# A change to a kernel

A Trainium2 kernel in raw Bass. Each change is traced through the code before it is run; then its result is given, and at the end why.

## The inputs

From the reference program:

~~~python
D_MODEL = 1024
BATCH = 1
SEQ = 512
DEPTH = 1
A_HEADS = 8
A_HEAD_DIM = 64
A_WIDTH = A_HEADS * A_HEAD_DIM
MOBA_BLOCK = 256
MOBA_TOPK = 3
MOBA_QCHUNK = 32
ROPE_THETA = 10000.0
B_HEADS = 4
B_HEAD_DIM = 128
B_WIDTH = B_HEADS * B_HEAD_DIM
MLSTM_CHUNK = 64
CONV_WIDTH = 4
D_FF = ((8 * D_MODEL + 3 * 256 - 1) // (3 * 256)) * 256
NORM_EPS = 1e-6
IN_SIZES = [A_WIDTH, A_WIDTH, A_WIDTH,
            2 * B_WIDTH,
            B_WIDTH, B_WIDTH,
            B_HEADS, B_HEADS,
            D_MODEL, D_MODEL]
IN_WIDTH = sum(IN_SIZES)
IN_SPLITS = [int(s) for s in np.cumsum(IN_SIZES)[:-1]]
CHUNK = 64
QBLK = 128
A_QBLK = CHUNK
HEAD_DIM = 64
A_DIM = A_HEADS * HEAD_DIM
IDX_HEADS = 8
IDX_DIM = 64
TOPK_MAX = 256
B_HEADS_2 = 8
B_DIM = B_HEADS_2 * HEAD_DIM
C_HEADS = 4
C_HEAD_DIM = 128
C_DIM = C_HEADS * C_HEAD_DIM
N_MEM = 256
N_BRANCH = 3
D_FF_2 = ((8 * D_MODEL // 3 + 255) // 256) * 256
REL_BUCKETS = 32
REL_MAX_DIST = 128
EPS = 1e-6
N_IN = sum(SPLIT_SIZES)
def setup_inputs(seed=0):
    out = dict(first_inputs(seed))
    for name, value in second_inputs(seed + 1).items():
        if name != "x":
            out[name + "_2"] = value
    return out
def setup_inputs(seed=0):
    import zlib
    import numpy as np
    out = dict(_drawn_inputs(seed))
    spreads = {}
    factors = {'b_igate': 64.0,
     'mlstm_norm_g': 3.429,
     'b_gate_2': 8.0,
     'g_mem_2': 8.0,
     'g_mix_post_2': 3.449,
     'g_ffn_pre_2': 3.342,
     'g_ffn_post_2': 16.196,
     'rel_bias_2': 4.226}
    for name, (base, spread) in spreads.items():
        noise = np.random.default_rng([zlib.crc32(name.encode()), seed]).standard_normal(out[name].shape)
        drawn = base * np.exp(spread * noise) if base else spread * noise
        out[name] = __import__('jax').numpy.asarray(drawn.astype(out[name].dtype))
    for name, factor in factors.items():
        out[name] = (out[name] * factor).astype(out[name].dtype)
    return out
~~~

## The kernel

This version passes the check below. Parts that the changes do not touch are left out, as marked.

~~~python
from contextlib import ExitStack, contextmanager
import numpy as np
import concourse.bass as bass
from concourse import mybir
from concourse.alu_op_type import AluOpType as ALU
F32 = mybir.dt.float32
F32R = mybir.dt.float32r
BF16 = mybir.dt.bfloat16
ACT = mybir.ActivationFunctionType
AX = mybir.AxisListType
P = 128
T = 512
QT = T // P
DM = 1024
KT = DM // P
# ... lines 16 to 18 left out
NHA, DA = 8, 64
# ... lines 20 to 27 left out
R = 3
AHEAD = R - 1
STAGES = [
    ("mk", 4), ("mv", 4), ("gif", 1), ("qkb", 8), ("vb", 4), ("ob", 4), ("va", 4), ("qa", 4), ("ka", 4),
    ("merge1", 24), ("out1", 8), ("ffn1", 44), ("down1a", 11), ("down1b", 11),
    ("iq", 4), ("ikw", 1), ("cq", 4), ("bv", 4), ("bq", 4), ("bk", 4), ("av", 4), ("aq", 4), ("ak", 4),
    ("merge2", 36), ("out2", 8), ("ffn2", 44), ("down2a", 11), ("down2b", 11),
]
FIRST = {}
# ... lines 37 to 40 left out
VEC = {}
_c = 0
for _name, _n in [("mem", KT), ("mix", KT), ("ffn", KT), ("fin", KT), ("mix2", KT), ("post2", KT), ("ffn2", KT),
                  ("fpost2", KT), ("bg", 3 * KT), ("conv", 4 * KT), ("mg", NHB), ("bi", 1), ("bf", 1)]:
    VEC[_name] = _c
    _c += _n
NVEC = _c
# ... lines 48 to 55 left out
class Tally:
    def __init__(self, eng, sem):
        self.eng, self.sem, self.base, self.local = eng, sem, 0, 0
    def value(self):
        return self.base + self.local
# ... lines 61 to 63 left out
    def step(self, ins):
        self.mark(ins)
        self.eng.wait_ge(self.sem, self.value())
# ... lines 67 to 69 left out
def repeat(eng, n, body):
    starts = [t.value() for t, _ in body]
    with eng.Fori(0, n) as i:
        for (t, per), s in zip(body, starts):
            t.base, t.local = i * per + s, 0
        yield i
    for (t, per), s in zip(body, starts):
        assert t.local == per, (t.sem, t.local, per)
        t.base, t.local = s + n * per, 0
def build(nc, stream, xT, memT, vecs, tabs, relb, outT):
    with ExitStack() as ctx, ExitStack() as work:
# ... lines 81 to 92 left out
        w_hi = fixed("w_hi", [P, R, DM], F32R)
        w_lo = fixed("w_lo", [P, R, DM], F32R)
# ... lines 95 to 104 left out
        vec = fixed("vec", [P, NVEC], F32)
# ... lines 106 to 114 left out
        before = kept[:, TAB["before"]:TAB["before"] + P]
# ... lines 116 to 118 left out
        tmp = [ar(f"tmp{i}", [P, T], F32, 98 + 2 * i) for i in range(6)]
# ... lines 120 to 131 left out
        sob = ar("sob", [P, 4, T], F32, 48)
        m1_hi = ar("m1_hi", [P, KT, T], F32R, 56)
        m1_lo = ar("m1_lo", [P, KT, T], F32R, 72)
# ... lines 135 to 164 left out
        bias = ar("bias", [P, NHA, T], F32, 82)
        st = [ar(f"st{i}", [P, T], F32, 64 + 2 * i) for i in range(4)]
        m2_hi = ar("m2_hi", [P, KT, T], F32R, 82)
        m2_lo = ar("m2_lo", [P, KT, T], F32R, 64)
# ... lines 169 to 175 left out
        ps = ctx.enter_context(nc.psum_tensor("ps", [P, 8, T], F32))
# ... lines 177 to 181 left out
        w_used = sem("w_used")
        bank_free = [sem(f"bank_free{b}") for b in range(8)]
        loads = {n: sem(f"ld_{n}") for n in ("x", "mem", "vec", "kept", "masks", "rope", "bias_in", "g1", "g2", "bias", "ikdup")}
        dve_step = sem("dve_step")
        act_step = sem("act_step")
# ... lines 187 to 189 left out
        def named(n):
            if n not in nsem:
                nsem[n] = sem(n)
            return nsem[n]
# ... lines 194 to 196 left out
        PER_NORM = {"sq": KT, "add": KT - 1, "acc": 1, "ms": 1, "rs": 1}
        def of_norm(name, kind, value):
            before_it = NORMS.index(name) * PER_NORM[kind] if kind in PER_NORM else SPLITS.index(name) * KT
            return named("norm_" + kind), before_it + value
# ... lines 201 to 207 left out
        def transposed_out(eng, own, name, steps, keys, s):
# ... lines 209 to 213 left out
            dst, src = tmp[2 + s % 2][:, 0:nk], ps[:, 4 + s % 2, 0:nk]
            if s % 2 == 0:
                own.step(eng.activation(dst, src, ACT.Copy))
            else:
                own.step(eng.tensor_copy(dst, src))
            eng.sem_inc(bank_free[4 + s % 2], 1)
            eng.sem_inc(named(f"{name}_pt{s % 2}"), 1)
        @block.sync
        def _(sp):
            sp.dma_start(mem_in[:], memT).then_inc(loads["mem"], 16)
            sp.dma_start(vec[:], vecs).then_inc(loads["vec"], 16)
# ... lines 225 to 235 left out
            with sp.Fori(1, UNITS // R) as i:
                for s in range(R):
                    sp.wait_ge(lo_ready, i * R + (s - R + 1))
                    sp.dma_start(w_raw[:, s], stream[bass.ds(i * R + s, 1)].rearrange("a p n -> (a p) n"))\
# ... lines 240 to 248 left out
        def _(pool):
            with pool.Fori(0, UNITS // R) as i:
                for s in range(R):
                    pool.wait_ge(hi_ready, i * R + (s + 1))
                    pool.tensor_tensor(w_lo[:, s], w_raw[:, s], w_hi[:, s].bitcast(F32), ALU.subtract)\
                        .then_inc(lo_ready, 1)
            for t in range(UNITS // R * R, UNITS):
                pool.wait_ge(hi_ready, t + 1)
                pool.tensor_tensor(w_lo[:, t % R], w_raw[:, t % R], w_hi[:, t % R].bitcast(F32), ALU.subtract)\
                    .then_inc(lo_ready, 1)
        @block.tensor
        def _(pe):
            uses = [Tally(pe, bank_free[b]) for b in range(8)]
            mine = Tally(pe, pe_step)
            def acquire(b):
                v = uses[b].value()
                if not (isinstance(v, int) and v == 0):
                    pe.wait_ge(bank_free[b], v)
                uses[b].use()
            def split_mm(out, wh, wl, xh, xl, start, stop):
                pe.matmul(out, wh, xh, start=start, stop=False)
                pe.matmul(out, wh, xl, start=False, stop=False)
                return pe.matmul(out, wl, xh, start=False, stop=stop)
            def tile_unit(t, slot, b, xh, xl, n=T, ready=None):
                pe.wait_ge(lo_ready, t + 1)
                acquire(b)
                for k in range(KT):
# ... lines 276 to 278 left out
                    m = split_mm(ps[:, b, 0:n], w_hi[:, slot, c], w_lo[:, slot, c], xh[:, k], xl[:, k],
                                 k == 0, k == KT - 1)
                m.then_inc(w_used, 1)
            def token_unit(t, j, banks, xh, xl, ready=None):
                pe.wait_ge(lo_ready, t + 1)
                for k2 in range(2):
                    for i, b in enumerate(banks):
                        if j == 0 and k2 == 0:
                            acquire(b)
                        k = 2 * j + k2
                        m = split_mm(ps[:, b, :], xh[:, k, i * P:i * P + P], xl[:, k, i * P:i * P + P],
                                     w_hi[:, t % R, k2 * T:k2 * T + T], w_lo[:, t % R, k2 * T:k2 * T + T],
                                     k == 0, k == KT - 1)
                m.then_inc(w_used, 1)
# ... lines 293 to 302 stand in the diff
                u = FIRST[name]
                for j in range(n):
                    tile_unit(u + j, (u + j) % R, j % 2, xh, xl, cols, ready if j == 0 else None)
            def tokens(name, banks, xh, xl):
                for j in range(4):
                    token_unit(FIRST[name] + j, j, banks, xh, xl)
            def tiles_loop(name, n, xh, xl, ready=None):
                u, turn = FIRST[name], 2 * R
                for j in range(turn):
                    tile_unit(u + j, (u + j) % R, j % 2, xh, xl, T, ready if j == 0 else None)
                turns = n // turn
                if turns > 1:
                    with repeat(pe, turns - 1, [(uses[0], turn // 2), (uses[1], turn // 2)]) as i:
                        for j in range(turn):
                            tile_unit(i * turn + (u + turn + j), (u + j) % R, j % 2, xh, xl)
                for j in range(turns * turn, n):
                    tile_unit(u + j, (u + j) % R, j % 2, xh, xl)
            def down(name, banks):
                u = FIRST[name]
                def unit(t, slot, xh, xl, first=False, last=False):
                    pe.wait_ge(lo_ready, t + 1)
                    for k2 in range(2):
                        for n, b in enumerate(banks):
                            if first and k2 == 0:
                                acquire(b)
                            c = slice(k2 * T + n * P, k2 * T + n * P + P)
                            m = split_mm(ps[:, b, :], w_hi[:, slot, c], w_lo[:, slot, c], xh(k2), xl(k2),
# ... lines 330 to 332 left out
                    m.then_inc(w_used, 1)
# ... lines 334 to 336 left out
                with pe.Fori(0, 3) as i:
                    for j in range(R):
                        def dyn(side, j=j):
                            return lambda k2: side[:, bass.ds(i * (2 * R) + (2 * (1 + j) + k2), 1)]\
# ... lines 341 to 343 left out
            def norm(name, n):
                acquire(2)
                pe.wait_ge(*of_norm(name, "acc", 1))
                pe.matmul(ps[:, 2, 0:n], ones, tmp_acc(name), start=True, stop=True).then_inc(named("norm_ms"), 1)
            def softmax_attention(name, steps, tile_of, head_q, head_k, keys, values, extra, out_of, opens, ready):
# ... lines 349 to 351 left out
                for i in range(n + 2):
                    if i < n:
                        h, t = steps[i]
                        b = 2 + i % 2
                        acquire(b)
# ... lines 357 to 359 left out
                        for j, (c0, c1, add) in enumerate(adds):
                            m = pe.matmul(ps[:, b, c0:c1], identb[:, :], add, start=False, stop=j == len(adds) - 1)
                        m.then_inc(named(name + "_s"), 1)
                    if 1 <= i <= n:
# ... lines 364 to 366 left out
                        acquire(b)
# ... lines 368 to 372 left out
                    if i >= 2:
                        s = i - 2
                        h, t = steps[s]
                        if opens(h, t):
                            acquire(out_of(h)[0])
# ... lines 378 to 397 left out
            acquire(4)
            acquire(5)
# ... lines 400 to 413 left out
            for j in range(9):
# ... lines 415 to 417 left out
                if j >= 1:
                    b = 6 + (j - 1) % 2
                    pe.wait_ge(named("rope_in"), j)
                    acquire(b)
# ... lines 422 to 424 left out
            acquire(2)
# ... lines 426 to 429 left out
            for h in range(NHB):
                acquire(7)
                pe.matmul(ps[:, 7, :], sel[:, h * P:h * P + P], rows[:, 5, :], start=True, stop=True)\
                  .then_inc(named("bc_negm"), 1)
                acquire(6)
                pe.matmul(ps[:, 6, :], sel[:, h * P:h * P + P], rows[:, 6, :], start=True, stop=True)\
                  .then_inc(named("bc_negmt"), 1)
                for i in range(QT + 1):
                    if i < QT:
                        b = 2 + i % 2
                        acquire(b)
                        if h == 0 and i == 0:
                            pe.wait_ge(named("qkb_done"), 8)
# ... lines 443 to 445 left out
                    if i >= 1:
                        j = i - 1
                        if j == 0:
                            acquire(4)
                            acquire(5)
# ... lines 451 to 453 left out
                        pe.matmul(ps[:, 5, j * P:T], ones, x, start=j == 0, stop=j == QT - 1)\
                          .then_inc(named("ml_nd"), 1)
                pe.wait_ge(named("ml_sq"), h + 1)
                acquire(6)
                pe.matmul(ps[:, 6, :], ones, tmp[1][:, :], start=True, stop=True).then_inc(named("ml_ms"), 1)
            softmax_attention(
                "moba", A_STEPS, None, hq(qa), hk(ka), KEYS, lambda h, kb: va[:, kb, h * DA:h * DA + DA],
                lambda t: [(t * P, t * P + P, maska[:, :])], pair_rows, lambda h, t: h % 2 == 0 and t == 0,
                [(consts, 3), (named("rope_done"), 8), (named("va_copied"), 4)])
# ... lines 463 to 469 stand in the diff
                        tile_unit(t, slot, (j % 3) % 2, u_hi, u_lo)
                    else:
                        up_unit(t, slot, *((ya_hi, ya_lo) if kind == "a" else (yb_hi, yb_lo)))
            tiles_loop("out1", 8, m1_hi, m1_lo, ready=named("m1_lo_done"))
            norm("n_ffn", T)
            tiles_loop("ffn1", 44, u_hi, u_lo, ready=("n_ffn", "lo"))
            pe.wait_ge(named("ffn1_a"), FT)
            down("down1a", [2, 3, 4, 5])
            down("down1b", [6, 7, 0, 1])
# ... lines 479 to 483 left out
            acquire(6)
# ... lines 485 to 490 left out
            for s, (t, h) in enumerate(I_STEPS):
                b = 2 + s % 4
                acquire(b)
# ... lines 494 to 513 left out
            for s in range(n + 2):
                if s < n:
                    h, i = B_STEPS[s]
                    b = 2 + s % 4
                    acquire(b)
# ... lines 519 to 535 left out
                if s >= 2:
# ... lines 537 to 539 left out
                    if h % 2 == 0 and i == QT - 1:
                        acquire(bo)
                        pe.matmul(ps[:, bo, :], zero_l[:, :], zero_r[:, :], start=True, stop=False,
                                  skip_group_check=True)
                    pe.wait_ge(named("sb_a"), j + 1)
                    pe.matmul(ps[p0:p1, bo, i * P:T], bv[:, i, h * DA:h * DA + DA], tmp[j % 2][:, 0:T - i * P],
                              start=False, stop=h % 2 == 1 and i == 0, skip_group_check=True)\
                      .then_inc(named("sb_av"), 1)
            softmax_attention(
                "dsa", A_STEPS, None, hq(aq), hk(ak), KEYS, lambda h, kb: av[:, kb, h * DA:h * DA + DA],
                lambda t: [(0, KEYS[t], pick[:, MOFF[t]:MOFF[t] + KEYS[t]])], pair_rows,
                lambda h, t: h % 2 == 0 and t == 0,
                [(named("aq_copied"), 4), (named("ak_copied"), 4), (named("av_copied"), 4), (named("picked"), 5)])
            pe.wait_ge(named("dsa_y"), 4)
# ... lines 554 to 560 stand in the diff
                        tile_unit(t, slot, (j % 3) % 2, u_hi, u_lo)
                    else:
                        up_unit(t, slot, *{"a": (y2a_hi, y2a_lo), "b": (y2b_hi, y2b_lo), "c": (y2c_hi, y2c_lo)}[kind])
            tiles_loop("out2", 8, m2_hi, m2_lo, ready=named("m2_lo_done"))
            norm("n_post2", T)
            norm("n_ffn2", T)
            tiles_loop("ffn2", 44, u_hi, u_lo, ready=("n_ffn2", "lo"))
            pe.wait_ge(named("ffn2_a"), FT)
            down("down2a", [2, 3, 4, 5])
            down("down2b", [6, 7, 0, 1])
            norm("n_fpost2", T)
        @block.scalar
        def _(act):
            own = Tally(act, act_step)
            def feed(t, slot, turn):
                act.wait_ge(landed[slot], 16 * turn + 16)
                if not (isinstance(t, int) and t < R):
                    act.wait_ge(w_used, t - (R - 1))
                act.activation(w_hi[:, slot], w_raw[:, slot], ACT.Copy).then_inc(hi_ready, 1)
# ... lines 580 to 589 left out
            def square(name, src, n, k):
                if k == 0:
                    own.step(act.activation(tmp[2][:, 0:n], src(k), ACT.Square))
                    act.sem_inc(named("norm_sq"), 1)
                else:
                    if k >= 3:
                        act.wait_ge(*of_norm(name, "add", k - 2))
                    act.activation(tmp[k % 2][:, 0:n], src(k), ACT.Square).then_inc(named("norm_sq"), 1)
            def root(name, n):
                act.wait_ge(*of_norm(name, "ms", 1))
                own.step(act.activation(tmp[3][:, 0:n], ps[:, 2, 0:n], ACT.Ln, scale=1.0 / DM, bias=small[:, 8:9]))
                act.sem_inc(bank_free[2], 1)
                act.activation(tmp[3][:, 0:n], tmp[3][:, 0:n], ACT.Exp, scale=-0.5).then_inc(named("norm_rs"), 1)
            def norm_hi(name, dst, n):
                for k in range(KT):
                    act.wait_ge(*of_norm(name, "u", k + 1))
                    act.activation(dst[:, k], tmp[4 + k % 2][:, 0:n], ACT.Copy).then_inc(named("norm_hi"), 1)
            def copies(name, n, dst, off=0, scale=1.0, cols=T, func=ACT.Copy):
                for j in range(n):
                    t = FIRST[name] + j
                    feed_after(t)
                    act.wait_ge(w_used, t + 1)
                    b = (j + off) % 2
                    own.step(act.activation(dst(j), ps[:, b, 0:cols], func, scale=scale))
                    act.sem_inc(bank_free[b], 1)
                    act.sem_inc(named(name + "_copied"), 1)
            def token_copies(name, banks, dst):
                for j in range(4):
                    feed_after(FIRST[name] + j)
                act.wait_ge(w_used, FIRST[name] + 4)
                for i, b in enumerate(banks):
                    own.step(act.activation(dst[:, i], ps[:, b, :], ACT.Copy))
                    act.sem_inc(bank_free[b], 1)
                    act.sem_inc(named(name + "_copied"), 1)
            def loop_turns(name, n, epilogue, per=2 * R):
                u, turns = FIRST[name], n // per
# ... lines 626 to 628 left out
                if turns > 1:
                    with repeat(act, turns - 1, body_of(per)) as i:
# ... lines 631 to 633 left out
                for j in range(turns * per, n):
# ... lines 635 to 639 left out
            def softmax_act(name, steps, keys, scale, src, opens_after, yhi):
                n = len(steps)
                for i in range(n + 3):
                    if i < n:
# ... lines 644 to 648 left out
                        own.step(act.activation(tmp[i % 2][:, 0:nk], src(i, nk), ACT.Exp, bias=small[:, i % 2:i % 2 + 1],
                                                scale=scale, accum_out=small[:, 2 + i % 2:3 + i % 2]))
                        if src is from_ps:
                            act.sem_inc(bank_free[2 + i % 2], 1)
                        act.sem_inc(named(name + "_p"), 1)
                    s = i - 1
                    if 0 <= s < n and s % 2 == 0:
                        transposed_out(act, own, name, steps, keys, s)
# ... lines 657 to 683 left out
            own.step(act.activation(gvals[:, 0:320], ps[0:NHA, 4, 0:320], ACT.Copy))
            act.sem_inc(bank_free[4], 1)
            own.step(act.activation(gvals[:, 320:640], ps[0:NHA, 5, 0:320], ACT.Copy))
            act.sem_inc(bank_free[5], 1)
# ... lines 688 to 692 left out
            act.wait_ge(loads["g1"], 16)
            act.dma_start(g_rep.rearrange("(p m) -> p m", p=P),
                          g_one.rearrange("(a m) -> a m", a=1).broadcast_to([P, NHA * 640])).then_inc(loads["g2"], 16)
            t = FIRST["gif"]
            feed_after(t)
            act.wait_ge(w_used, t + 1)
            own.step(act.activation(rows[:, 0, :], ps[0:4, 0, :], ACT.Copy))
            own.step(act.activation(rows[:, 1, :], ps[32:36, 0, :], ACT.Copy))
            act.sem_inc(bank_free[0], 1)
            act.sem_inc(named("rows_in"), 1)
# ... lines 703 to 733 stand in the diff
                                        scale=DA ** -0.5 if j < 4 else 1.0))
                act.sem_inc(bank_free[j % 2], 1)
                act.sem_inc(named("rope_in"), 1)
            act.wait_ge(named("acol_ps"), 1)
            own.step(act.activation(acol[:, :], ps[:, 2, 0:QT * NHB], ACT.Copy))
            act.sem_inc(bank_free[2], 1)
            act.sem_inc(named("acol_done"), 1)
            act.wait_ge(named("rope_done"), 8)
            for h in range(NHB):
# ... lines 743 to 745 left out
                own.step(act.activation(tmp[0][:, :], ps[:, 6, :], ACT.Exp))
                act.sem_inc(bank_free[6], 1)
                for i in range(QT):
                    act.wait_ge(named("ml_arg"), QT * h + i + 1)
                    n = T - i * P
                    act.activation(em[i % 2][:, 0:n], em[i % 2][:, 0:n], ACT.Exp).then_inc(named("ml_w"), 1)
# ... lines 752 to 754 left out
                own.step(act.activation(tmp[3][:, :], ps[:, 6, :], ACT.Ln, scale=1.0 / DB, bias=small[:, 8:9]))
                act.sem_inc(bank_free[6], 1)
                act.activation(tmp[3][:, :], tmp[3][:, :], ACT.Exp, scale=-0.5).then_inc(named("ml_rs"), 1)
# ... lines 758 to 761 left out
            def merge_act(name, kinds, with_bias, turns):
                u = FIRST[name]
                n = len(kinds)
                gates = kinds.count("g")
                gate_used, gate_made = named(name + "_gused"), named(name + "_ge")
                used = Tally(act, gate_used)
                with repeat(act, turns, [(own, gates), (used, gates)]) as i:
                    for j, kind in enumerate(kinds):
                        feed_loop(u, j, i, n)
                        if kind != "g":
                            continue
                        g = j % 3
                        act.wait_ge(w_used, i * n + (u + j + 1))
# ... lines 775 to 785 stand in the diff
                u = FIRST[name]
                for j in range(8):
                    feed_after(u + j)
                    act.wait_ge(named(name + "_done"), j + 1)
                    square(norm_name, src, T, j)
            out_act("out1", "n_ffn", lambda k: hT[:, k])
            root("n_ffn", T)
            norm_hi("n_ffn", u_hi, T)
            def ffn_act(name):
                used = Tally(act, named(name + "_a"))
                made = named(name + "_e")
                def epilogue(t, j):
                    if j % 2 == 0:
# ... lines 799 to 806 stand in the diff
                u = FIRST[name]
                feed_after(u)
                if u + 10 + AHEAD < UNITS:
                    with act.Fori(0, 3) as i:
                        for j in range(R):
                            feed_loop(u + 1, j, i, R)
                    feed_after(u + 10)
                else:
                    for j in range(1, 11):
# ... lines 816 to 829 left out
            act.dma_start(bias[:, :, :], bass.AP(g_rep.tensor, 127, [[NHA * 640 - 1, P], [640, NHA], [1, T]]))\
               .then_inc(loads["bias"], 16)
# ... lines 832 to 834 left out
            act.wait_ge(w_used, t + 1)
            own.step(act.activation(ik[0:64, :], ps[0:64, 0, :], ACT.Copy))
            act.dma_start(ik[64:128, :], ik[0:64, :]).then_inc(loads["ikdup"], 16)
            own.step(act.activation(iwt[:, :], ps[64:64 + NHA, 0, :], ACT.Copy))
            act.sem_inc(bank_free[0], 1)
# ... lines 840 to 842 left out
            own.step(act.activation(iws[:, :], ps[:, 6, 0:QT * NHA], ACT.Copy, scale=IW_SCALE))
            act.sem_inc(bank_free[6], 1)
            act.sem_inc(named("iws_done"), 1)
            for s, (t, h) in enumerate(I_STEPS):
# ... lines 847 to 849 left out
                own.step(act.activation(tmp[2 + s % 2][:, 0:KEYS[t]], ps[:, 2 + s % 4, 0:KEYS[t]], ACT.Relu,
                                        scale=DA ** -0.5))
                act.sem_inc(bank_free[2 + s % 4], 1)
# ... lines 853 to 855 left out
            copies("bq", 4, lambda j: bq[:, j, :], 1, scale=DA ** -0.5)
            copies("bk", 4, lambda j: bk[:, j, :], 1)
            token_copies("av", [2, 3, 4, 5], av)
            copies("aq", 4, lambda j: aq[:, j, :], 1, scale=DA ** -0.5)
# ... lines 860 to 863 left out
            for s in range(n + 2):
                if s < n:
# ... lines 866 to 868 left out
                    own.step(act.activation(st[0][:, 0:w], st[0][:, 0:w], ACT.Exp))
                    if s >= 1:
                        act.wait_ge(named("sb_sp"), s)
                    act.activation(st[1][:, 0:w], st[0][:, 0:w], ACT.Ln, bias=1.0).then_inc(named("sb_ln"), 1)
                if 1 <= s <= n:
# ... lines 874 to 879 left out
                    own.step(act.activation(tmp[j % 2][:, 0:w], ps[:, 2 + j % 4, 0:w], ACT.Exp))
                    act.sem_inc(bank_free[2 + j % 4], 1)
# ... lines 882 to 890 left out
            merge_act("merge2", "ggaggbggc", True, 4)
# ... lines 892 to 903 left out
        def _(dve):
            own = Tally(dve, dve_step)
            step = own.step
            def v(name, k):
                return vec[:, VEC[name] + k:VEC[name] + k + 1]
            def add_square(name, n, k):
# ... lines 910 to 912 left out
                step(dve.tensor_tensor(tmp[2][:, 0:n], tmp[2][:, 0:n], tmp[k % 2][:, 0:n], ALU.add))
# ... lines 914 to 916 left out
            def norm_split(name, gain, src, n, hi, lo):
                dve.wait_ge(*of_norm(name, "rs", 1))
                def low(k):
                    dve.wait_ge(*of_norm(name, "hi", k + 1))
                    step(dve.tensor_tensor(lo[:, k], tmp[4 + k % 2][:, 0:n], hi[:, k].bitcast(F32), ALU.subtract))
                    dve.sem_inc(named("norm_lo"), 1)
                for k in range(KT):
                    step(dve.scalar_tensor_tensor(out=tmp[4 + k % 2][:, 0:n], in0=src(k), scalar=v(gain, k),
                                                  in1=tmp[3][:, 0:n], op0=ALU.mult, op1=ALU.mult))
                    dve.sem_inc(named("norm_u"), 1)
# ... lines 927 to 935 stand in the diff
                for i in range(n + 4):
                    s = i - 2
                    if 0 <= s < n and s % 2 == 1:
                        transposed_out(dve, own, name, steps, keys, s)
                    if i < n:
                        h, t = steps[i]
                        nk = keys[t]
                        src = ps[:, 2 + i % 2, 0:nk]
                        dve.wait_ge(named(name + "_s"), i + 1)
                        if i >= 2:
                            dve.wait_ge(named(name + "_p"), i - 1)
                        if biased:
                            c = T - nk
                            step(dve.tensor_tensor(tmp[4 + i % 2][:, 0:nk], src, bias[:, h, c:T], ALU.add))
                            dve.sem_inc(bank_free[2 + i % 2], 1)
                            src = tmp[4 + i % 2][:, 0:nk]
                        step(dve.tensor_reduce(small[:, 4:5], src, AX.X, ALU.max))
                        nb.step(dve.tensor_scalar(small[:, i % 2:i % 2 + 1], small[:, 4:5], -scale, None, ALU.mult))
                    s = i - 1
                    if 0 <= s < n:
                        dve.wait_ge(named(name + "_p"), s + 1)
                        step(dve.reciprocal(small[:, 5:6], small[:, 2 + s % 2:3 + s % 2]))
                        if s >= 2:
                            dve.wait_ge(named(name + "_t"), s - 1)
                        step(dve.tensor_scalar(diag[:, s % 2, :], ident, small[:, 5:6], None, ALU.mult))
                        dve.sem_inc(named(name + "_diag"), 1)
                    s = i - 4
                    if s >= 0 and opens_after(*steps[s]) is not None:
# ... lines 964 to 966 left out
                        dve.sem_inc(bank_free[b], 1)
# ... lines 968 to 974 left out
            dve.wait_ge(loads["vec"], 16)
# ... lines 976 to 983 left out
            step(dve.tensor_scalar(rows[:, 0, :], rows[:, 0, :], vec[0:4, VEC["bi"]:VEC["bi"] + 1], None, ALU.add))
            step(dve.tensor_scalar(rows[:, 1, :], rows[:, 1, :], vec[0:4, VEC["bf"]:VEC["bf"] + 1], None, ALU.add))
            step(dve.scalar_tensor_tensor(out=rows[:, 2, :], in0=rows[:, 1, :], scalar=-1.0, in1=rows[:, 1, :],
                                          op0=ALU.mult, op1=ALU.min))
            dve.sem_inc(named("rows_abs"), 1)
            step(dve.memset(rows[:, 7, :], 1.0))
            def conv(j):
# ... lines 991 to 993 left out
                dve.wait_ge(w_used, t + 1)
                c = VEC["conv"] + 4 * j
                step(dve.tensor_scalar(y[:, :], ps[:, b, :], vec[:, c + 3:c + 4], None, ALU.mult))
                for back in (1, 2, 3):
                    step(dve.scalar_tensor_tensor(out=y[:, back:T], in0=ps[:, b, 0:T - back],
                                                  scalar=vec[:, c + 3 - back:c + 4 - back], in1=y[:, back:T],
                                                  op0=ALU.mult, op1=ALU.add))
                dve.sem_inc(bank_free[b], 1)
                dve.sem_inc(named("conv_y"), 1)
# ... lines 1003 to 1009 stand in the diff
                dve.sem_inc(named("qkb_done"), 1)
            conv(0)
            dve.wait_ge(named("rows_ln"), 1)
            step(dve.tensor_scalar(rows[:, 1, :], rows[:, 1, :], 0.0, None, ALU.min))
            step(dve.tensor_tensor(rows[:, 1, :], rows[:, 1, :], rows[:, 2, :], ALU.subtract))
            step(dve.tensor_tensor_scan(rows[:, 2, :], rows[:, 7, :], rows[:, 1, :], 0.0, ALU.mult, ALU.add))
            step(dve.tensor_tensor(rows[:, 3, :], rows[:, 0, :], rows[:, 2, :], ALU.subtract))
            step(dve.tensor_tensor_scan(rows[:, 4, :], rows[:, 3, :], rows[:, 3, :], 0.0, ALU.max, ALU.max))
            step(dve.tensor_scalar(rows[:, 5, :], rows[:, 4, :], -1.0, None, ALU.mult))
            step(dve.tensor_tensor(rows[:, 6, :], rows[:, 5, :], rows[:, 2, :], ALU.subtract))
            dve.sem_inc(named("rows_done"), 1)
            for j in range(1, 8):
# ... lines 1022 to 1031 stand in the diff
                dve.wait_ge(named("rope_in"), j + 1)
                step(dve.tensor_tensor(dst, tmp[j % 2][:, :], cos[:, :], ALU.mult))
                dve.wait_ge(named("rope_perm"), j + 1)
                step(dve.tensor_tensor(tmp[2][:, :], ps[:, 6 + j % 2, :], sin[:, :], ALU.mult))
                dve.sem_inc(bank_free[6 + j % 2], 1)
# ... lines 1037 to 1042 stand in the diff
                    n = T - i * P
                    step(dve.tensor_scalar(em[i % 2][:, 0:n], ps[:, 7, i * P:T],
                                           acol[:, NHB * i + h:NHB * i + h + 1], 0.0, ALU.add, ALU.min))
                    dve.sem_inc(named("ml_arg"), 1)
                arg(0)
                for i in range(QT):
                    if i + 1 < QT:
                        arg(i + 1)
                    else:
                        dve.sem_inc(bank_free[7], 1)
# ... lines 1053 to 1055 left out
                    step(dve.tensor_tensor(w[:, 0:P], w[:, 0:P], upto, ALU.mult))
# ... lines 1057 to 1059 left out
                    step(dve.tensor_tensor(em[2 + i % 2][:, 0:n], ps[:, 2 + i % 2, 0:n], w[:, 0:n], ALU.mult))
                    dve.sem_inc(bank_free[2 + i % 2], 1)
# ... lines 1062 to 1064 left out
                step(dve.scalar_tensor_tensor(out=tmp[1][:, :], in0=ps[:, 5, :], scalar=-1.0, in1=tmp[1][:, :],
                                              op0=ALU.mult, op1=ALU.max))
                dve.sem_inc(bank_free[5], 1)
                step(dve.reciprocal(tmp[1][:, :], tmp[1][:, :]))
                step(dve.tensor_tensor(tmp[2][:, :], ps[:, 4, :], tmp[1][:, :], ALU.mult))
                dve.sem_inc(bank_free[4], 1)
                dve.sem_inc(named("ml_h"), 1)
                dve.wait_ge(named("ml_rs"), h + 1)
                step(dve.scalar_tensor_tensor(out=tmp[4][:, :], in0=tmp[2][:, :], scalar=v("mg", h), in1=tmp[3][:, :],
                                              op0=ALU.mult, op1=ALU.mult))
                step(dve.tensor_tensor(tmp[2][:, :], tmp[4][:, :], sob[:, h, :], ALU.mult))
                dve.sem_inc(named("ml_y"), 1)
                dve.wait_ge(named("yb_hi"), h + 1)
# ... lines 1078 to 1110 stand in the diff
                        k = i * 2 + g
                        acc = tmp[2 + g][:, :].unsqueeze(1)
                        hi = m_hi[:, bass.ds(k, 1)]
                        step(dve.tensor_scalar(hi, acc, 1.0, None, ALU.mult))
# ... lines 1115 to 1121 stand in the diff
                dve.sem_inc(bank_free[j % 2], 1)
                dve.sem_inc(named("out1_done"), 1)
                if j >= 1:
                    add_square("n_ffn", T, j - 1)
            add_square("n_ffn", T, KT - 1)
            norm_split("n_ffn", "ffn", lambda k: hT[:, k], T, u_hi, u_lo)
            def ffn_dve(name):
                u, per = FIRST[name], 2 * R
                made = Tally(dve, named(name + "_e"))
                dve.sem_inc(named(name + "_eused"), 1)
# ... lines 1132 to 1142 stand in the diff
                    a = tmp[3][:, :].unsqueeze(1)
                    step(dve.tensor_scalar(a_hi[:, bass.ds(k, 1)], a, 1.0, None, ALU.mult))
# ... lines 1145 to 1151 stand in the diff
                    pair(u + 2 * j, j)
            def down_ready(name, n):
                if n < 3:
                    dve.wait_ge(named(name), n + 1)
                else:
                    dve.wait_ge(w_used, FIRST[name] + 11)
            ffn_dve("ffn1")
            for half, (name, banks) in enumerate((("down1a", [2, 3, 4, 5]), ("down1b", [6, 7, 0, 1]))):
                for n, b in enumerate(banks):
                    k = 4 * half + n
                    down_ready(name, n)
                    step(dve.tensor_tensor(hT[:, k], ps[:, b, :], hT[:, k], ALU.add))
                    dve.sem_inc(bank_free[b], 1)
# ... lines 1165 to 1169 left out
            for k in range(KT):
                step(dve.scalar_tensor_tensor(out=hT[:, k], in0=hT[:, k], scalar=v("fin", k), in1=tmp[3][:, :],
                                              op0=ALU.mult, op1=ALU.mult))
# ... lines 1173 to 1178 left out
            for s, (t, h) in enumerate(I_STEPS):
# ... lines 1180 to 1183 left out
                if h == 0:
                    step(dve.tensor_scalar(w, x, c, None, ALU.mult))
                else:
                    step(dve.scalar_tensor_tensor(out=w, in0=x, scalar=c, in1=w, op0=ALU.mult, op1=ALU.add))
# ... lines 1188 to 1191 left out
            for t in range(1, QT):
# ... lines 1193 to 1197 left out
                step(dve.tensor_scalar(pick[:, MOFF[t]:MOFF[t] + KEYS[t]], w, TAKEN, MASKED,
                                       ALU.not_equal, ALU.mult))
# ... lines 1200 to 1206 left out
            for s in range(n + 2):
                if s < n:
# ... lines 1209 to 1218 left out
                    step(dve.scalar_tensor_tensor(out=st[0][:, 0:w], in0=sp[:, 0:w], scalar=-2.0, in1=z,
                                                  op0=ALU.mult, op1=ALU.add))
                    dve.sem_inc(named("sb_abs"), 1)
                    dve.wait_ge(named("sb_ln"), s + 1)
                    step(dve.tensor_tensor(sp[:, 0:w], sp[:, 0:w], st[1][:, 0:w], ALU.add))
                    step(dve.tensor_tensor(sp[:, 0:P], sp[:, 0:P], before, ALU.mult))
                    dve.sem_inc(named("sb_sp"), 1)
                    if i > 0:
# ... lines 1227 to 1229 left out
                        if i < QT - 1:
                            step(dve.tensor_tensor(new[:, (i + 1) * P:T], old[:, (i + 1) * P:T], sp[:, P:w], ALU.add))
                        step(dve.tensor_copy(new[:, i * P:(i + 1) * P], sp[:, 0:P]))
                        dve.sem_inc(named("sb_acc"), 1)
                if s >= 2:
                    j = s - 2
                    h, i = B_STEPS[j]
                    if h % 2 == 1 and i == 0:
                        y = h // 2
                        dve.wait_ge(named("sb_yhi"), y + 1)
                        step(dve.tensor_tensor(y2b_lo[:, y], ps[:, pair_bank(h), :], y2b_hi[:, y].bitcast(F32),
                                               ALU.subtract))
                        dve.sem_inc(bank_free[pair_bank(h)], 1)
# ... lines 1243 to 1249 stand in the diff
                dve.sem_inc(bank_free[j % 2], 1)
                dve.sem_inc(named("out2_done"), 1)
                if j >= 1:
                    add_square("n_post2", T, j - 1)
            add_square("n_post2", T, KT - 1)
            def post(name, gain, src, signal):
                dve.wait_ge(*of_norm(name, "rs", 1))
                for k in range(KT):
                    step(dve.scalar_tensor_tensor(out=tmp[4][:, :], in0=src[:, k], scalar=v(gain, k), in1=tmp[3][:, :],
                                                  op0=ALU.mult, op1=ALU.mult))
                    step(dve.tensor_tensor(hT[:, k], hT[:, k], tmp[4][:, :], ALU.add))
# ... lines 1261 to 1267 left out
            for half, (name, banks) in enumerate((("down2a", [2, 3, 4, 5]), ("down2b", [6, 7, 0, 1]))):
                for n, b in enumerate(banks):
# ... lines 1270 to 1272 left out
                    dve.sem_inc(bank_free[b], 1)
# ... lines 1274 to 1287 left out
def turns_of(kinds, gates, ups):
# ... lines 1289 to 1293 left out
def weight_stream(a):
# ... lines 1295 to 1307 left out
    s = {
# ... lines 1309 to 1313 left out
        "merge1": turns_of(None, [k_tiles(cols(w1, 3592 + DM * b, DM)) for b in range(2)],
# ... lines 1315 to 1322 left out
        "merge2": turns_of(None, [k_tiles(cols(w2, 4168 + DM * b, DM)) for b in range(3)],
# ... lines 1324 to 1332 left out
def packed_vectors(a):
    rows = np.zeros((P, NVEC), np.float32)
    def put(name, x):
        rows[:x.shape[0], VEC[name]:VEC[name] + x.shape[1]] = x
    for name, key in (("mem", "g_mem_2"), ("mix", "norm_mix_g"), ("ffn", "norm_ffn_g"), ("mix2", "g_mix_pre_2"),
                      ("post2", "g_mix_post_2"), ("ffn2", "g_ffn_pre_2"), ("fpost2", "g_ffn_post_2"),
                      ("bg", "b_gate_2"), ("mg", "mlstm_norm_g")):
# ... lines 1340 to 1345 left out
def tables():
# ... lines 1347 to 1370 left out
    put("sel", np.repeat(np.eye(NHB, dtype=np.float32), P, 1))
# ... lines 1372 to 1399 left out
~~~

## The check

Each version is built for the chip and then run in the instruction-level simulator with its race detector on. The run must end, and the outputs must be finite and agree with the reference within bounds. A version can fail by a data race, a semaphore race, a deadlock, NaN or inf, wrong values, a read of memory that it has not written, or a refusal by the build. The simulator fills memory that was never written with NaN and refuses most reads of bytes that still belong to an earlier tile.

## Change 1, to the kernel above

~~~diff
--- before.py
+++ after.py
@@ -293,10 +293,10 @@
             def up_unit(t, slot, yh, yl):
                 pe.wait_ge(lo_ready, t + 1)
                 for n2 in range(2):
-                    acquire(n2)
+                    acquire(2 + n2)
                     for k in range(4):
                         c = slice((4 * n2 + k) * P, (4 * n2 + k + 1) * P)
-                        m = split_mm(ps[:, n2, :], w_hi[:, slot, c], w_lo[:, slot, c], yh[:, k], yl[:, k],
+                        m = split_mm(ps[:, 2 + n2, :], w_hi[:, slot, c], w_lo[:, slot, c], yh[:, k], yl[:, k],
                                      k == 0, k == 3)
                 m.then_inc(w_used, 1)
             def tiles(name, n, xh, xl, cols=T, ready=None):
@@ -463,7 +463,7 @@
             pe.wait_ge(named("moba_y"), 4)
             pe.wait_ge(named("yb_done"), 4)
             u = FIRST["merge1"]
-            with repeat(pe, 4, [(uses[0], 4), (uses[1], 4)]) as i:
+            with repeat(pe, 4, [(uses[b], 2) for b in range(4)]) as i:
                 for j, kind in enumerate("ggaggb"):
                     t, slot = i * 6 + (u + j), (u + j) % R
                     if kind == "g":
@@ -554,7 +554,7 @@
             pe.wait_ge(named("mem_y"), 4)
             pe.wait_ge(named("sb_y"), 4)
             u = FIRST["merge2"]
-            with repeat(pe, 4, [(uses[0], 6), (uses[1], 6)]) as i:
+            with repeat(pe, 4, [(uses[b], 3) for b in range(4)]) as i:
                 for j, kind in enumerate("ggaggbggc"):
                     t, slot = i * 9 + (u + j), (u + j) % R
                     if kind == "g":
@@ -703,31 +703,28 @@
             for j in range(8):
                 t = FIRST["qkb"] + j
                 feed_after(t)
-                if j == 1:
+                if j == 0:
                     act.wait_ge(named("rows_abs"), 1)
                     own.step(act.activation(rows[:, 2, :], rows[:, 2, :], ACT.Exp))
                     act.activation(rows[:, 2, :], rows[:, 2, :], ACT.Ln, bias=1.0).then_inc(named("rows_ln"), 1)
                 act.wait_ge(named("conv_y"), j + 1)
-                act.activation(tmp[2 + j % 2][:, :], tmp[j % 2][:, :], ACT.Exp, scale=-1.0)\
-                   .then_inc(named("conv_e"), 1)
+                act.activation(tmp[2 + j % 2][:, :], tmp[j % 2][:, :], ACT.Sigmoid).then_inc(named("conv_e"), 1)
             token_copies("vb", [2, 3, 4, 5], vb)
             for j in range(4):
                 t = FIRST["ob"] + j
                 feed_after(t)
                 act.wait_ge(w_used, t + 1)
-                if j == 0:
-                    act.wait_ge(named("qkb_done"), 8)
-                if j >= 2:
-                    act.wait_ge(named("sob_done"), j - 1)
                 b = (j + 1) % 2
-                own.step(act.activation(tmp[2 + j % 2][:, :], ps[:, b, :], ACT.Exp, scale=-1.0))
+                own.step(act.activation(sob[:, j], ps[:, b, :], ACT.Sigmoid))
                 act.sem_inc(bank_free[b], 1)
-                act.sem_inc(named("sob_e"), 1)
+                act.sem_inc(named("sob_done"), 1)
             token_copies("va", [2, 3, 4, 5], va)
             for j in range(8):
                 t = FIRST["qa"] + j
                 feed_after(t)
                 act.wait_ge(w_used, t + 1)
+                if j == 0:
+                    act.wait_ge(named("qkb_done"), 8)
                 if j >= 2:
                     act.wait_ge(named("rope_done"), j - 1)
                 own.step(act.activation(tmp[j % 2][:, :], ps[:, j % 2, :], ACT.Copy,
@@ -775,11 +772,12 @@
                         act.wait_ge(gate_used, used.value() + 1)
                         used.use()
                         if with_bias:
-                            act.wait_ge(named(name + "_gx"), used.value())
-                            own.step(act.activation(tmp[g][:, :], tmp[g][:, :], ACT.Exp, scale=-1.0))
+                            act.sem_inc(named("gate_waited"), 1)
+                            b = vec[:, bass.ds(i * 2 + (VEC["bg"] + KT * (j // 3) + g), 1)]
+                            own.step(act.activation(tmp[g][:, :], ps[:, g, :], ACT.Sigmoid, bias=b))
                         else:
-                            own.step(act.activation(tmp[g][:, :], ps[:, g, :], ACT.Exp, scale=-1.0))
-                            act.sem_inc(bank_free[g], 1)
+                            own.step(act.activation(tmp[g][:, :], ps[:, g, :], ACT.Sigmoid))
+                        act.sem_inc(bank_free[g], 1)
                         act.sem_inc(gate_made, 1)
             merge_act("merge1", "ggaggb", False, 4)
             def out_act(name, norm_name, src):
@@ -799,8 +797,7 @@
                         act.wait_ge(w_used, t + 1)
                         act.wait_ge(named(name + "_eused"), used.value() + 1)
                         used.use()
-                        act.activation(tmp[0][:, :], ps[:, 0, :], ACT.Exp, scale=-1.0)\
-                           .then_inc(made, 1)
+                        act.activation(tmp[0][:, :], ps[:, 0, :], ACT.Sigmoid).then_inc(made, 1)
                 ffn_e["more"] = [(used, R)]
                 loop_turns(name, 44, epilogue)
             def down_act(name, norm_name, src, half):
@@ -927,9 +924,6 @@
                     if k >= 1:
                         low(k - 1)
                 low(KT - 1)
-            def sigmoid(dst, e):
-                step(dve.tensor_scalar(e, e, 1.0, None, ALU.add))
-                step(dve.reciprocal(dst, e))
             def softmax_dve(name, steps, keys, scale, biased, opens_after, yhi, ylo):
                 n = len(steps)
                 nb = Tally(dve, named(name + "_nb"))
@@ -1003,7 +997,6 @@
             def silu(j):
                 dve.wait_ge(named("conv_e"), j + 1)
                 e = tmp[2 + j % 2][:, :]
-                sigmoid(e, e)
                 step(dve.scalar_tensor_tensor(out=qkb[:, j, :], in0=tmp[j % 2][:, :],
                                               scalar=1.0 if j < 4 else DENSE_SCALE, in1=e,
                                               op0=ALU.mult, op1=ALU.mult))
@@ -1022,10 +1015,6 @@
                 conv(j)
                 silu(j - 1)
             silu(7)
-            for j in range(4):
-                dve.wait_ge(named("sob_e"), j + 1)
-                sigmoid(sob[:, j, :], tmp[2 + j % 2][:, :])
-                dve.sem_inc(named("sob_done"), 1)
             dve.wait_ge(loads["rope"], 64)
             for j in range(8):
                 dst = (qa if j < 4 else ka)[:, j % 4, :]
@@ -1037,6 +1026,7 @@
                 step(dve.tensor_tensor(dst, dst, tmp[2][:, :], ALU.add))
                 dve.sem_inc(named("rope_done"), 1)
             dve.wait_ge(named("acol_done"), 1)
+            dve.wait_ge(named("sob_done"), 4)
             for h in range(NHB):
                 dve.wait_ge(named("bc_negm"), h + 1)
                 def arg(i):
@@ -1078,33 +1068,26 @@
                 step(dve.tensor_tensor(yb_lo[:, h], tmp[2][:, :], yb_hi[:, h].bitcast(F32), ALU.subtract))
                 dve.sem_inc(named("yb_done"), 1)
             softmax_dve("moba", A_STEPS, KEYS, 1.0, False, pair_end, ya_hi, ya_lo)
-            def merge_dve(name, kinds, m_hi, m_lo, gate_bias):
+            def merge_dve(name, kinds, m_hi, m_lo):
                 u, n = FIRST[name], len(kinds)
                 branches = n // 3
                 made = Tally(dve, named(name + "_ge"))
-                count = 4 * branches + 2 + 4 * (branches - 1) + 4 + (2 * branches if gate_bias else 0)
+                count = 2 + 4 * (branches - 1) + 4
                 dve.sem_inc(named(name + "_gused"), 2)
                 with repeat(dve, 4, [(own, count), (made, 2 * branches)]) as i:
                     for br in range(branches):
-                        for g in range(2 if gate_bias else 0):
-                            dve.wait_ge(w_used, i * n + (u + 3 * br + g + 1))
-                            b = vec[:, bass.ds(i * 2 + (VEC["bg"] + KT * br + g), 1)]
-                            step(dve.tensor_scalar(tmp[g][:, :], ps[:, g, :], b, None, ALU.add))
-                            dve.sem_inc(bank_free[g], 1)
-                            dve.sem_inc(named(name + "_gx"), 1)
                         for g in range(2):
                             made.use()
                             dve.wait_ge(named(name + "_ge"), made.value())
-                            sigmoid(tmp[g][:, :], tmp[g][:, :])
                         dve.wait_ge(w_used, i * n + (u + 3 * br + 3))
                         for g in range(2):
                             acc = tmp[2 + g][:, :]
                             if br == 0:
-                                step(dve.tensor_tensor(acc, ps[:, g, :], tmp[g][:, :], ALU.mult))
-                                dve.sem_inc(bank_free[g], 1)
+                                step(dve.tensor_tensor(acc, ps[:, 2 + g, :], tmp[g][:, :], ALU.mult))
+                                dve.sem_inc(bank_free[2 + g], 1)
                             else:
-                                step(dve.tensor_tensor(tmp[4][:, :], ps[:, g, :], tmp[g][:, :], ALU.mult))
-                                dve.sem_inc(bank_free[g], 1)
+                                step(dve.tensor_tensor(tmp[4][:, :], ps[:, 2 + g, :], tmp[g][:, :], ALU.mult))
+                                dve.sem_inc(bank_free[2 + g], 1)
                                 step(dve.tensor_tensor(acc, acc, tmp[4][:, :], ALU.add))
                             dve.sem_inc(named(name + "_gused"), 1)
                     for g in range(2):
@@ -1115,7 +1098,7 @@
                         step(dve.tensor_tensor(m_lo[:, bass.ds(k, 1)], acc, m_hi[:, bass.ds(k, 1)].bitcast(F32),
                                                ALU.subtract))
                 dve.sem_inc(named(name[:1] + name[-1] + "_lo_done"), KT)
-            merge_dve("merge1", "ggaggb", m1_hi, m1_lo, False)
+            merge_dve("merge1", "ggaggb", m1_hi, m1_lo)
             for j in range(KT):
                 dve.wait_ge(w_used, FIRST["out1"] + j + 1)
                 step(dve.tensor_tensor(hT[:, j], ps[:, j % 2, :], hT[:, j], ALU.add))
@@ -1132,11 +1115,9 @@
                 def pair(t, k):
                     made.use()
                     dve.wait_ge(named(name + "_e"), made.value())
-                    e = tmp[0][:, :]
-                    sigmoid(tmp[1][:, :], e)
+                    step(dve.tensor_tensor(tmp[2][:, :], ps[:, 0, :], tmp[0][:, :], ALU.mult))
+                    dve.sem_inc(bank_free[0], 1)
                     dve.sem_inc(named(name + "_eused"), 1)
-                    step(dve.tensor_tensor(tmp[2][:, :], ps[:, 0, :], tmp[1][:, :], ALU.mult))
-                    dve.sem_inc(bank_free[0], 1)
                     dve.wait_ge(w_used, t + 2)
                     step(dve.tensor_tensor(tmp[3][:, :], ps[:, 1, :], tmp[2][:, :], ALU.mult))
                     dve.sem_inc(bank_free[1], 1)
@@ -1145,7 +1126,7 @@
                     step(dve.tensor_tensor(a_lo[:, bass.ds(k, 1)], a, a_hi[:, bass.ds(k, 1)].bitcast(F32), ALU.subtract))
                     dve.sem_inc(named(name + "_a"), 1)
                 turns = 44 // per
-                with repeat(dve, turns, [(own, 6 * R), (made, R)]) as i:
+                with repeat(dve, turns, [(own, 4 * R), (made, R)]) as i:
                     for j in range(R):
                         pair(i * per + (u + 2 * j), i * R + j)
                 for j in range(turns * R, FT):
@@ -1243,7 +1224,7 @@
                         dve.sem_inc(named("sb_y"), 1)
             dve.wait_ge(loads["bias"], 16)
             softmax_dve("dsa", A_STEPS, KEYS, 1.0, True, pair_end, y2a_hi, y2a_lo)
-            merge_dve("merge2", "ggaggbggc", m2_hi, m2_lo, True)
+            merge_dve("merge2", "ggaggbggc", m2_hi, m2_lo)
             for j in range(KT):
                 dve.wait_ge(w_used, FIRST["out2"] + j + 1)
                 step(dve.tensor_copy(o2[:, j], ps[:, j % 2, :]))
~~~

### Trace

1. The hunks, in order.
 - `up_unit`: accumulators move from banks 0/1 to 2/3.
 - PE merge1 `repeat`: tallies for four banks, 2 each.
 - PE merge2 `repeat`: four banks, 3 each.
 - ACT front: `rows_ln` work moves from j=1 to j=0; Sigmoid replaces Exp in `conv_e`; `ob` writes `sob` directly and signals `sob_done`; the `qkb_done` wait moves to the `qa` loop.
 - `merge_act`: Sigmoid with a per-trip bias column, new semaphore `gate_waited`, bank g freed by ACT in both merges.
 - `ffn_act`: Sigmoid into tmp[0].
 - DVE: `sigmoid` removed; `silu`, the `sob` loop, `merge_dve`, the FFN pair and their counts follow.
 - DVE: a wait for `sob_done` 4 is added before the mLSTM heads, and both `merge_dve` calls lose an argument.

2. PE bank tallies. In merge1, "ggaggb" has gates j=0,1,3,4 with bank `(j % 3) % 2` = 0,1,0,1, so banks 0 and 1 get 2 uses each. Two up units acquire banks 2 and 3 once each, so 2 uses each. This matches `(uses[b], 2)`. In merge2 there are six gates (3 per bank) and three up units (3 per bank), matching `(uses[b], 3)`, so the assert in `repeat` holds.

3. Who frees those banks? ACT frees bank g once per gate: 2 per trip per bank in merge1, 3 in merge2. DVE frees `2 + g` once per branch: 2 and 3. Every use has one free.
 Could a free from an earlier phase meet a merge wait on bank 2? `acquire(2)` waits for the count of all earlier uses, and DVE's merge free comes only after `w_used` of the up unit that followed that acquire. The increments are ordered. Later `norm("n_ffn")` acquires bank 2 with the base that `repeat` advanced, so it waits for the last DVE free.

4. Can the merge deadlock? On trip 0, `gused` starts at 2, so ACT does j=0 and j=1, frees banks 0 and 1, and makes `ge` = 2. PE runs the up unit j=2 in banks 2/3. DVE then sees `ge` 2 and `w_used` u+3, multiplies, frees 2 and 3, and raises `gused` to 4. ACT's j=3 needs 3 and j=4 needs 4, and both arrive. The up unit j=5 needs banks 2/3 freed by branch 0, which depends only on j=0..2.
 A feed for unit u+j+2 waits for unit u+j-1 to finish. At j=3 that is the first up unit, whose banks were free at entry. A middle trip repeats this with the bases advanced, and the last trip, i=3, has the same dependencies. No cycle appears.

5. The merge's data. ACT writes tmp[g] after `gate_used`, and DVE raises `gused` only after the stepped multiply that read tmp[g]. In merge2 ACT is now the first writer of tmp[0] and tmp[1], where DVE was. Are earlier readers finished? DVE's opening `sem_inc(..._gused, 2)` follows its stepped dsa work. PE's reads in dsa precede the merge tile whose `w_used` ACT waits for, and the Trainium skill's TensorE page says matmuls complete in program order. The read of `ps[:, g]` by ACT also follows that wait. DVE's removed `w_used` waits guarded only its removed reads of banks 0/1.

6. The bias column. The old form was `VEC["bg"] + KT * br + g + 2i`. The new one uses `KT * (j // 3) + g`; j=0,1,3,4,6,7 give br=0,0,1,1,2,2 and g=0,1,0,1,0,1, the same columns. On the last trip at j=7, the offset is 6+16+1 = 23, inside the 24 columns. ACTIVATE computes `func(scale * in + bias)` with a `[128,1]` pointer bias, by the Trainium skill's ScalarE page, so the sum is the same. The `vec` load is ordered before ACT through DVE, which waits `loads["vec"]` before raising `rows_abs`.
 Does a register-held bias address build on ACT? The Trainium skill does not say. No printed line refuses it. `gate_waited` stands between the waits and this instruction, and nothing waits on it, so no wait can be met wrongly.

7. DVE merge count. Branch 0 has 2 steps, each later branch 4, and the split 2 per g, hence 4. The sum `2 + 4 * (branches - 1) + 4` agrees: 10 for merge1, 14 for merge2. ACT still has one `own.step` per gate.

8. Convolution part. ACT j=0 waits `rows_abs`, which DVE raises before `conv(0)`, then produces `rows_ln`, which DVE awaits after `conv(0)`. No circle. The memset of row 7 does not touch row 2.
 Sigmoid j=2 overwrites tmp[2]. It follows `conv_y` 3, raised after conv(2), which DVE issues after the stepped silu(0) that read tmp[2]. `silu` multiplies by the sigmoid directly, the value it formerly computed from Exp.

9. `sob`. The old loop wrote it on DVE after silu(7); now ACT writes it after `w_used` of `ob`, possibly with silu(7) pending. Is anything still using KiB 48 to 56? ACT has waited `conv_y` 8, so DVE work through conv(7) is finished, and PE's earlier matmuls are behind `w_used`. Silu(7) touches tmp[1], tmp[3] and `qkb[:, 7]`. The tmp tiles start at 98. The address of `qkb` is left out, but `qkb` already had to live beside `sob` until mLSTM in the passing layout. The early `va` copies are likewise beside a live `qkb`, since `va` is needed by moba after mLSTM. The reader is closed by DVE's `wait_ge(named("sob_done"), 4)`; all four increments come from ACT after stepped writes.

10. The moved `qkb_done` wait. The `qa` loop writes tmp[0] and tmp[1], read by silu(6) and silu(7). At j=0 ACT now waits `qkb_done` 8 before both. The old `ob` waits protected tmp[2]/tmp[3], which `ob` no longer writes. The rope multiply on DVE writes tmp[2] after silu(7), itself behind all `conv_e`.

11. FFN. ACT writes tmp[0] after `eused`; DVE reads it and bank 0 in one stepped multiply, then frees bank 0 and raises `eused`. ACT's bank-0 read ended before `made`. Steps per pair are four: two multiplies, hi, lo, which fits `4 * R`. Remaining pairs run outside `repeat`.

12. Weighing: the tallies, orders and values all close on printed lines. The riskiest new access is ACT's bias read through `bass.ds` inside the loop; its column range closes by step 6 and its legality is only partly supported. The early `sob` write is next, closed by `conv_y`, `w_used` and `sob_done` 4. The forecast is that the check is passed.

Verdict before the run: it passes the check (chance of passing: 85 in 100).

### Result

The version passed the check.

## Why change 1 passed

A near version failed with a data race:

~~~text
RaceCondition: Single-core race (core 0)
WRITE(tmp0_67) without proper synchronization with prior op READ(tmp0_67) which is DVE instruction #97, but this WRITE is only synchronized with DVE instructions through #96.
Prior Instruction I-9135 : DVE TensorScalarPtr wait:S[conv_e]>=7 out=[dt.float32@qkb_81_set+3072:[[4096, 128], [1, 512]]] in=[dt.float32@tmp0_67_set:[[512, 128], [1, 512]], 0.0883883461356163, dt.float32@tmp2_69_set:[[512, 128], [1, 512]]] op0=AluOpType.mult reverse0=False op1=AluOpType.mult reverse1=False apply_transpose=False is_tensor_scalar_addr=False is_scalar_tensor_tensor=True is_tensor_tensor_scan=False negate_second_output=False  update:S[dve_step]++1
[cut]
~~~

From that version to this one:

~~~diff
--- before.py
+++ after.py
@@ -724,4 +724,6 @@
                 feed_after(t)
                 act.wait_ge(w_used, t + 1)
+                if j == 0:
+                    act.wait_ge(named("qkb_done"), 8)
                 if j >= 2:
                     act.wait_ge(named("rope_done"), j - 1)
~~~

The easiest place to break was the reuse of tmp[0] and tmp[1] in the `qa` loop. DVE issues `conv(7)`, then `silu(6)`, then `silu(7)`; these silu calls read tmp[0] and tmp[1]. On ACT, the `conv_e` loop ends behind `conv_y` 8, which proves only that conv(7) is done. The change takes `act.wait_ge(named("qkb_done"), 8)` out of the `ob` loop, where it had also covered the later `qa` copies on the same queue. It puts the wait at j == 0 of the `qa` loop, before the first `own.step(act.activation(tmp[j % 2][:, :], ps[:, j % 2, :], ACT.Copy,`. `qkb_done` is raised after each stepped silu, so 8 covers both reads.

The near version lacks just those two lines. Its message names the reader: DVE #97, waiting `conv_e` >= 7 and writing `qkb` at +3072, which is 6 × 512, so silu(6). The write to tmp0 is ordered only through #96, likely the last step of conv(7). The message does not print the writer; it is likely the `qa` copy at j = 0. A race on tmp[1] with silu(7) at j = 1 is not run.

The rule, from the message, is that a write must be ordered after every earlier read of the same bytes on another engine.

The trace in hindsight. The forecast was right. Step 10 decided it: it names tmp[0] and tmp[1], their readers silu(6) and silu(7), and the moved `qkb_done` wait, which is what the near version lacks. The column 23 of 24 in step 6, the counts 10 and 14 in step 7 and the four steps in step 11 recount correctly. Step 9 rests on the left-out address of `qkb`, which it says. Step 6 left open whether a register-held bias column builds on ACT; the result settles that the build and the simulator take it, and settles nothing about the chip.

To carry over. When a change redirects an engine's output and drops or moves a wait, check which later writes on the same queue relied on that wait, here the `qa` copies into tmp[0] and tmp[1] behind the pending silu reads.
